# A change to a kernel

A Trainium2 kernel in raw Bass. Each change is traced through the code before it is run; then its result is given, and at the end why.

## The inputs

From the reference program:

~~~python
D_MODEL = 1024
BATCH = 1
SEQ = 256
DEPTH = 1
CHUNK = 64
LEFT_CHUNKS = 8
BAND = (LEFT_CHUNKS + 1) * CHUNK
N_HEADS = 8
HEAD_DIM = 64
ATTN_W = N_HEADS * HEAD_DIM
CONV_W = D_MODEL // 2
CONV_K = 3
MAX_REL_PAST = 256
NUM_REL = (CHUNK - 1) + MAX_REL_PAST + 1
PLE_DIM = 256
N_GROUPS = 4
EXPERTS_PER_GROUP = 8
N_EXPERTS = N_GROUPS * EXPERTS_PER_GROUP
TOP_K = 2
D_EXPERT = 512
BLK = 128
EPS = 1e-6
IN_WIDTHS = [ATTN_W, ATTN_W, ATTN_W, CONV_W, CONV_W, CONV_W, D_MODEL, D_MODEL]
IN_TOTAL = sum(IN_WIDTHS)
SPLITS = [int(v) for v in np.cumsum(IN_WIDTHS)[:-1]]
MEM_LEN = 256
NEG_INF = -1e30
BIG = 1e30
GLA_HEADS = 4
GLA_DK = 64
GLA_DV = 128
GLA_RANK = 16
GLA_TAU = 16.0
GLA_CHUNK = 64
NSA_HEADS = 8
NSA_KV_GROUPS = 2
NSA_HPG = NSA_HEADS // NSA_KV_GROUPS
NSA_DH = 64
CMP_BLOCK = 32
CMP_STRIDE = 16
CMP_HIDDEN = 128
SLC_BLOCK = 64
SLC_TOPK = 16
WINDOW = 512
Q_BLOCK = 128
REL_BUCKETS = 32
REL_MAX_DIST = 2048
XA_HEADS = 4
XA_DH = D_MODEL // XA_HEADS
PEER_HEADS = 8
def setup_inputs(seed=0):
    out = dict(first_inputs(seed))
    for name, value in second_inputs(seed + 1).items():
        if name != "x":
            out[name + "_2"] = value
    return out
def setup_inputs(seed=0):
    import zlib
    import numpy as np
    out = dict(_drawn_inputs(seed))
    spreads = {}
    factors = {'g_q': 4.453,
     'g_k': 8.0,
     'b_group': 4.688,
     'b_router': 6.493,
     'g_ple': 6.606,
     'b_ple_gate': 5.897,
     'norm_mix_2': 2.733,
     'gla_gate_b_2': 2.753,
     'gla_out_norm_2': 4.922,
     'cmp_pos_k_2': 8.0,
     'norm_xattn_2': 8.0,
     'norm_mem_2': 8.0,
     'norm_ffn_2': 23.2,
     'norm_final_2': 7.609,
     'cmp_pos_v_2': 2.942}
    for name, (base, spread) in spreads.items():
        noise = np.random.default_rng([zlib.crc32(name.encode()), seed]).standard_normal(out[name].shape)
        drawn = base * np.exp(spread * noise) if base else spread * noise
        out[name] = jnp.asarray(drawn.astype(out[name].dtype))
    for name, factor in factors.items():
        out[name] = (out[name] * factor).astype(out[name].dtype)
    return out
~~~

## The kernel

This version passes the check below. Parts that the changes do not touch are left out, as marked.

~~~python
from contextlib import ExitStack
import numpy as np
import concourse.bass as bass
from concourse import mybir
F32 = mybir.dt.float32
F32R = mybir.dt.float32r
U32 = mybir.dt.uint32
ALU = mybir.AluOpType
ACT = mybir.ActivationFunctionType
X = mybir.AxisListType.X
P = 128
T = 256
TT = T // P
D = 1024
KT = D // P
# ... lines 16 to 18 left out
DH = 64
REL = 320
EXPERTS = 32
GROUPS = 4
PER_GROUP = EXPERTS // GROUPS
FF = 512
FT = FF // P
SLOTS = 64
BATCH = 4
BATCHES = EXPERTS // BATCH
# ... lines 29 to 40 left out
TOPK = 16
NKEYS = 128
RING = 6
SLOT = KT * 512
# ... lines 45 to 69 left out
def weight_slots(w):
    def cols(name, a, b):
        return w[name][0].rearrange("(k p) n -> p k n", p=P)[:, :, a:b]
    def pairs(name):
        return [[(0, cols(name, 512 * j, 512 * j + 512))] for j in range(2)]
    first = [[(0, cols("w_in", 512 * j, 512 * j + 512))] for j in range(10)]
    first += [[(0, cols("w_pa", 512 * j, 512 * j + 512)), (SLOT // 2, cols("w_pc", 512 * j, 512 * j + 512))]
              for j in range(2)]
    first += pairs("w_o")
    later = pairs("w_ple_gate") + [[(0, cols("w_ple_proj", 0, D))]]
    later += [[(0, cols("w_in_2", a, b))] for a, b in
# ... lines 81 to 84 left out
def build(nc, w, buckets, out):
    with ExitStack() as ctx:
# ... lines 87 to 89 left out
        def S(name):
            if name not in sems:
                sems[name] = ctx.enter_context(nc.semaphore(name))
            return sems[name]
        bank = [ctx.enter_context(nc.psum_tensor(f"bank{i}", [P, 512], F32)) for i in range(8)]
# ... lines 95 to 102 left out
        h = sb("h", [P, TT, D])
# ... lines 104 to 120 left out
        gatew = sb("gatew", [P, TT, EXPERTS])
# ... lines 122 to 141 left out
        slot = [arena[:, SLOT * r:SLOT * (r + 1)] for r in range(RING)]
# ... lines 143 to 155 left out
        xn = scratch(0, TT, D)
# ... lines 157 to 168 left out
        cin = scratch(B0, 4, T + 2)
        mT = scratch(B0 + 5120, KT, T)
        wgr = scratch(B0, KT, 36)
        silu_h = scratch(B0 + 512, FT, T)
        hidT = scratch(B0 + 2048, FT, T)
        def part(name, at, *shape):
            return nc.alloc_sbuf_tensor_at(name, [P, *shape], F32R, offset=at)
        def scratch_part(name, at, *shape):
            return part(name, arena_at + 4 * (SCR + at), *shape)
        M0 = B0 + 512
        picked = scratch(M0, TT, EXPERTS)
        place = scratch(M0 + 64, TT, EXPERTS + 2)
        row_w = scratch(M0 + 136, 1)
        fold = scratch(M0 + 160, SLOTS)
        xn_lo = scratch_part("xn_lo", 0, TT, D)
        a1 = scratch(2048, FF)
        a3 = scratch(2560, FF)
        hidP = scratch_part("hidP", B0, FT, 2, SLOTS)
        xn_hi = scratch_part("xn_hi", M0 + 256, TT, D)
        pick = part("pick", small_at, 2, TT, BATCH, 2 * SLOTS)
        pickT = scratch_part("pickT", M0 + 2304, TT, P)
        gathP = scratch_part("gathP", M0 + 2560, 2, BATCH, KT, 2 * SLOTS)
        hid = scratch(M0 + 10752, FT * SLOTS)
        out_hi = scratch_part("out_hi", M0 + 11008, D)
        out_lo = scratch_part("out_lo", M0 + 12032, D)
        PORTIONS, HI_BUFS = 6, 3
        w_hi = scratch_part("w_hi", M0 + 15104, 2, 4, 512)
        hi_buf = [scratch_part(f"w_hi_{r}", M0 + 13056 + 2048 * r, 4, 512) for r in range(HI_BUFS)]
        slot_lo = [part(f"slot_lo_{r}", arena_at + 4 * SLOT * r, SLOT) for r in range(RING)]
        nT_hi = scratch_part("nT_hi", 0, KT, T)
        nT_lo = part("nT_lo", nT_at, KT, T)
        w_in_hi = scratch_part("w_in_hi", B0 + 3072, 2, KT, T)
        w_in2_hi = [scratch_part("w_in2_hi_0", B0 + 7680, KT, T), scratch_part("w_in2_hi_1", B0 + 14336, KT, T)]
        log_tmp = scratch(2048, 2, T)
        gain_row = scratch(M0 + 9216, D)
        def portion_of(ring, e, g):
            v = ring[(MOE_AT + 3 * e + g // 2) % RING]
            if g < 4:
                return v[:, 2048 * (g % 2):2048 * (g % 2) + 2048].rearrange("p (k n) -> p k n", n=512)
# ... lines 208 to 215 stand in the diff
        def wait_portion(eng, e, g):
            if g < 4:
                eng.wait_ge(S("w13_used"), 4 * e + g + 1)
            else:
                eng.wait_ge(S("w2_used"), 2 * e + g - 3)
        def wait_lo(eng, e, g):
            eng.wait_ge(S("w_lo"), turn_of[e, g] + 1)
        def pick_of(e, t):
            return pick[:, e // BATCH % 2, t, e % BATCH, :]
        p_tok = scratch(B0, TT, 256)
        pT = scratch(B0 + 512, 2, T)
        gate_t = scratch(B0 + 1024, TT, D)
        gqkT = scratch(B0, 4, T)
        gv = scratch(B0 + 1024, TT, 512)
        gr = scratch(B0 + 2048, TT, 512)
        loga = scratch(B0 + 3072, 2, T)
        bcum = scratch(B0 + 3584, 2, T)
        nqT = scratch(B0 + 4096, 4, T)
        kvT = scratch(B0 + 5120, 4, T)
        v_sw = scratch(B0 + 6144, 2, TT, P)
        dupT = scratch(B0 + 6656, 4, T)
        catT = scratch(B0 + 7680, KT, T)
        q_dec = scratch(B0 + 9728, 2, T)
        gla_a = scratch(B0 + 10240, GLA_HEADS, 2, T)
        diag = scratch(B0 + 12288, NSUB, SUB, SUB)
        k_dec = scratch(0, 2, 2, T)
        o_gla = scratch(1024, TT, 512)
        cmp_w1 = scratch(B0 + 10240, 2, SUB, P)
        cmp_in = scratch(B0 + 14336, 2, SUB, 2, N_CMP)
        bias_sw = scratch(B0 + 10240, HEADS, T)
        bias_c = scratch(B0 + 12288, HEADS, T)
        dist_oh = scratch(B0 + 9728, T)
        dist_row = scratch(B0 + 10240, TAB)
        mem_tok = scratch(B0, TT, D)
        xkT = scratch(B0 + 2048, KT, T)
        xv = scratch(B0 + 4096, TT, D)
        xqT = scratch(B0 + 6144, KT, T)
        xoT = scratch(B0 + 8192, KT, T)
        TABLE = NKEYS * T
        gtab = piece(0, NKEYS, T)
        PR = 4
        down = [piece(TABLE + D * r, D) for r in range(PR)]
        DT = TABLE + PR * D
# ... lines 259 to 267 left out
        u_hi = part("u_hi", arena_at + 4 * (TABLE + 2048), 2, D)
        u_lo = part("u_lo", arena_at + 4 * (TABLE + 4096), 2, D)
        up = [piece(TABLE + 6144 + D * r, D) for r in range(PR)]
# ... lines 271 to 287 left out
        gfin = scratch(B0, D)
        iota16 = iota[:, 0:TOPK]
        first, later = weight_slots(w)
        NF = len(first)
        MOE_AT, LATE_AT = NF, NF + 3 * EXPERTS
        landed = [S(f"slot_landed_{r}") for r in range(RING)]
        split_slots = [n for n, pieces in enumerate(first) if len(pieces) > 1]
        def slot_ready(eng, n, i=0):
            extra = sum(1 for m in split_slots if m % RING == n % RING and m <= n)
            eng.wait_ge(landed[n % RING], i * 16 + 16 * (n // RING + 1 + extra))
        def slot_view(n, kt, width):
            return slot[n % RING][:, 0:kt * width].rearrange("p (k n) -> p k n", n=width)
# ... lines 300 to 471 left out
        def norm_act(act, chain, tag, src):
            for t in range(TT):
                chain(nc.scalar.activation(xn[:, t, :], src[:, t, :], ACT.Square, accum_out=stat[:, 0, t:t + 1]))
            nc.scalar.activation(stat[:, 1, :], stat[:, 0, :], ACT.Sqrt, bias=eps[:, 0:1],
                                 scale=1.0 / D).then_inc(S("norm_rms"), 1)
# ... lines 477 to 502 left out
        def project_T(pe, tag, wv, kt, c0, cols, src):
            b = tile_bank(pe, tag)
            for k in range(kt):
                mm = nc.tensor.matmul(b[0:cols, 0:T], lhsT=wv[:, k, c0:c0 + cols], rhs=src[:, k, :],
                                      start=k == 0, stop=k == kt - 1)
            mm.then_inc(S("tile_done"), 1)
        def project_tok(pe, tag, wv, kt, c0, cols, t, src, bias=None):
            b = tile_bank(pe, tag)
            if bias is not None:
                nc.tensor.matmul(b[:, 0:cols], lhsT=ones[0:1, :], rhs=bias, start=True, stop=False)
            for k in range(kt):
                mm = nc.tensor.matmul(b[:, 0:cols], lhsT=src[:, k, P * t:P * t + P], rhs=wv[:, k, c0:c0 + cols],
# ... lines 515 to 530 left out
        def layer_part(p, n, half, which):
            if which == "hi":
                if n < MOE_AT:
# ... lines 534 to 537 left out
            ring = (slot if which == "whole" else slot_lo)[n % RING]
            return ring[:, :].rearrange("p (k n) -> p k n", n=512)[:, :, T * half:T * half + T]
        def layer_hi(act, p, n, half):
            if p - 2 in portion_done:
                act.wait_ge(*portion_done[p - 2])
            slot_ready(act, n)
            nc.scalar.copy(layer_part(p, n, half, "hi"), layer_part(p, n, half, "whole")).then_inc(S("layer_hi"), 1)
        def layer_act(act, tag, read, before=None):
# ... lines 546 to 622 left out
        def residual_pe(pe, tag, at, src):
            for j in range(2):
                slot_ready(pe, at + j)
# ... lines 626 to 636 left out
        def toeplitz(tensor, offset, step, rows, heads, pitch, width):
            return bass.AP(tensor=tensor, offset=offset, ap=[[step, rows], [pitch, heads], [1, width]])
        block = ctx.enter_context(nc.Block())
        @block.tensor
        def _(pe):
# ... lines 642 to 668 left out
            for s in range(10, 12):
                slot_ready(pe, s)
# ... lines 671 to 685 left out
            pe.wait_ge(S("router_in"), 16 * 4)
            for t in range(TT):
                project_tok(pe, ("router", t), wgr, KT, 0, 36, t, nT, br36[0:1, :])
            pe.wait_ge(S("picked_ready"), 1)
            b = bank[0]
            nc.tensor.matmul(b[:, 0:EXPERTS], lhsT=earlier[:, :], rhs=picked[:, 0, :], start=True, stop=True)
            nc.tensor.matmul(b[:, 64:64 + EXPERTS], lhsT=earlier[:, :], rhs=picked[:, 1, :], start=True, stop=False)
            nc.tensor.matmul(b[:, 64:64 + EXPERTS], lhsT=ones[:, :], rhs=picked[:, 0, :], start=False, stop=True)
            nc.tensor.matmul(b[:, 128:128 + EXPERTS], lhsT=ones[:, :], rhs=picked[:, 0, :], start=True, stop=False)
            nc.tensor.matmul(b[:, 128:128 + EXPERTS], lhsT=ones[:, :], rhs=picked[:, 1, :], start=False,
                             stop=True).then_inc(S("rows_counted"), 1)
            phase_end(pe, "pe")
            phases["routed"] = phases["pe"]
            def gather(g, k):
                pe.wait_ge(S("pick_ready"), g + 1)
                if KT * g + k:
                    pe.wait_ge(S("gath_read"), KT * g + k)
                for x, xp in enumerate((xn_hi, xn_lo)):
                    for t in range(TT):
                        mm = nc.tensor.matmul(bank[0][:, T * x:T * x + T], lhsT=xp[:, t, P * k:P * k + P],
                                              rhs=pick[:, g % 2, t, :, 0:SLOTS], start=t == 0, stop=t == TT - 1)
                mm.then_inc(S("gathered"), 1)
            def portion(e, g, dst, stationary):
                pe.wait_ge(S("w_hi"), turn_of[e, g] + 1)
                for k in range(4):
                    nc.tensor.matmul(dst, lhsT=stationary(k), rhs=hi_of(e, g)[:, k, :],
                                     start=k == 0 and g in (0, 2, 4, 5), stop=False)
                wait_lo(pe, e, g)
                for k in range(4):
                    mm = nc.tensor.matmul(dst, lhsT=stationary(k), rhs=portion_of(slot_lo, e, g)[:, k, :], start=False,
                                          stop=k == 3 and g in (1, 3, 4, 5))
                mm.then_inc(S("w13_used" if g < 4 else "w2_used"), 1)
            def hidden(e, g):
                if g == 0:
                    pe.wait_ge(S("gath_read"), KT * (e // BATCH + 1))
                if e >= 2 and g % 2 == 0:
                    pe.wait_ge(S("out_lo"), 2 * (e - 2) + g // 2 + 1)
                portion(e, g, bank[2 + g // 2][:, :],
                        lambda k: gathP[:, e // BATCH % 2, e % BATCH, 4 * (g % 2) + k, :])
# ... lines 725 to 731 stand in the diff
                for x, (v, name) in enumerate(((a1, "a1_ready"), (a3, "a3_ready"))):
                    pe.wait_ge(S(name), e + 1)
                    for f in range(FT):
                        mm = nc.tensor.matmul(bank[1][:, T * x + SLOTS * f:T * x + SLOTS * f + SLOTS],
                                              lhsT=v[:, P * f:P * f + P], rhs=fold, start=True, stop=True)
                mm.then_inc(S("folded"), 1)
            def scatter(e, t):
                pe.wait_ge(S("out_lo"), 2 * e + 2)
                pe.wait_ge(S("turned_pick"), e + 1)
                for half in range(2):
                    for op in (out_hi, out_lo):
                        mm = nc.tensor.matmul(bank[4 + 2 * t + half][:, :], lhsT=pickT[:, t, :],
                                              rhs=op[:, 512 * half:512 * half + 512], start=e == 0 and op is out_hi,
                                              stop=e == EXPERTS - 1 and op is out_lo, skip_group_check=True)
                mm.then_inc(S("scattered"), 1)
            def turn_pick(e):
                pe.wait_ge(S("hid_ready"), e + 1)
                for t in range(TT):
                    nc.tensor.transpose(bank[1][:, P * (t + 1):P * (t + 2)], pick_of(e, t).bitcast(F32), ident[:, :])
                for t in range(TT):
                    mm = nc.tensor.matmul(bank[1][:, 0:1], lhsT=pick_of(e, t).bitcast(F32), rhs=gatew[:, t, e:e + 1],
                                          start=t == 0, stop=t == TT - 1)
                mm.then_inc(S("pick_turned"), 1)
            over = pe.value_load(overfull[0:1, 0:1], min_val=0, max_val=1)
            with pe.If(over < 1):
                for k in range(KT):
                    gather(0, k)
                for e in range(EXPERTS):
                    hidden(e, 0)
                    hidden(e, 1)
                    if e >= 2:
                        scatter(e - 2, 0)
                    hidden(e, 2)
                    if e >= 2:
                        scatter(e - 2, 1)
                    hidden(e, 3)
                    if e:
                        turn_pick(e - 1)
                        expert_rows(e - 1, 0)
# ... lines 771 to 777 left out
                for t in range(TT):
                    scatter(EXPERTS - 2, t)
                turn_pick(EXPERTS - 1)
                for half in range(2):
                    expert_rows(EXPERTS - 1, half)
                for t in range(TT):
                    scatter(EXPERTS - 1, t)
            with pe.Else():
                with pe.Fori(0, EXPERTS // 2) as i:
                    for j in range(2):
                        n = MOE_AT + 3 * j
                        slot_ready(pe, n, i)
                        slot_ready(pe, n + 1, i)
                        w1v, w3v = slot_view(n, KT, FF), slot_view(n + 1, KT, FF)
                        for f in range(FT):
                            pe.wait_ge(S("moe_hidden"), i * (2 * FT) + (FT * j + f + 1))
# ... lines 794 to 800 left out
                        slot_ready(pe, n + 2, i)
                        w2v = slot_view(n + 2, FT, D)
                        pe.wait_ge(S("moe_hidden"), i * (2 * FT) + FT * (j + 2))
                        for c in range(4):
                            t, half = c // 2, c % 2
                            pe.wait_ge(S("moe_added"), i * 8 + (4 * j + c + 1))
                            for f in range(FT):
                                mm = nc.tensor.matmul(bank[4 + c][:, :], lhsT=hidT[:, f, P * t:P * t + P],
                                                      rhs=w2v[:, f, 512 * half:512 * half + 512],
                                                      start=f == 0, stop=f == FT - 1)
                            mm.then_inc(S("moe_out"), 1)
                        pe.drain().then_inc(S("w2_used"), 2)
# ... lines 813 to 822 left out
            for j in range(2):
                n = LATE_AT + j
                slot_ready(pe, n)
# ... lines 826 to 831 left out
            slot_ready(pe, n)
            for j in range(2):
                for t in range(TT):
                    project_tok(pe, ("ple", j, t), slot_view(n, 2, D), 2, 512 * j, 512, t, pT)
# ... lines 836 to 840 left out
            slot_ready(pe, n)
# ... lines 842 to 844 left out
            slot_ready(pe, n + 1)
# ... lines 846 to 892 left out
            for u in range(NSUB):
                for c in range(2):
                    pe.wait_ge(S("k_dec_ready"), 2 * u + c + 1)
                    for r in range(2):
                        rows = slice(DH * r, DH * r + DH)
                        for st in range(1 if u < NSUB // 2 else 2):
                            mm = nc.tensor.matmul(bank[2 * c + r][:, T * st + SUB * u:T * st + SUB * u + SUB],
                                                  lhsT=k_dec[rows, u % 2, c, P * st:P * st + P],
                                                  rhs=q_dec[rows, c, SUB * u:SUB * u + SUB], start=True, stop=True)
                    mm.then_inc(S("k_dec_used"), 1)
            for n in range(4):
                c, part = n // 2, n % 2
                pe.wait_ge(S("diag_ready"), n + 1)
                for r in range(2):
                    rows = slice(DH * r, DH * r + DH)
                    dv = diag[rows, 8 * part:8 * part + 8, :, :].rearrange("p u t j -> p (u t) j")
                    for j in range(SUB):
                        mm = nc.tensor.matmul(bank[4 + 2 * c + r][:, P * part:P * part + P], lhsT=modmask[rows, SUB - 1 - j:SUB - 1 - j + P],
# ... lines 911 to 960 left out
            for t in range(TT):
                for q in range(4):
                    for x in range(4):
                        hp = 2 * (4 * (q % 2) + x) + q // 2
                        rows = slice(DH * (hp % 2), DH * (hp % 2) + DH)
                        mm = nc.tensor.matmul(bank[4 * t + q][:, P * x:P * x + P],
                                              lhsT=pqT[rows, hp // 2, P * t:P * t + P], rhs=skT[rows, hp // 2, :],
# ... lines 968 to 1032 left out
        def _(act):
            chain = Chain(act, S("act_chain"))
            for name, rows in ROWS:
# ... lines 1036 to 1038 left out
                act.dma_start(vrows[COL[name]:COL[name] + rows, :], src).then_inc(S("vrows_landed"), 16)
# ... lines 1040 to 1073 left out
            nc.scalar.activation(qk_stat[:, 1, :], qk_stat[:, 0, :], ACT.Sqrt, bias=eps[:, 0:1],
                                 scale=1.0 / DH).then_inc(S("qk_rms"), 1)
            act.wait_ge(S("bias1_in"), 32)
            phase_end(act, "act")
            attention_act(act, ATT1, units_block1())
            phase_end(act, "act")
            phase_end(act, "act")
            act.dma_start(wgr[:, :, 0:4], w["w_group"][0].rearrange("(k p) n -> p k n", p=P)).then_inc(S("router_in"), 16)
            act.dma_start(wgr[:, :, 4:36], w["w_router"][0].rearrange("(k p) n -> p k n", p=P)).then_inc(S("router_in"), 16)
            act.dma_start(br36[0:1, 0:4], w["b_group"]).then_inc(S("router_in"), 16)
            act.dma_start(br36[0:1, 4:36], w["b_router"]).then_inc(S("router_in"), 16)
            act.dma_start(gain_row[:, :], w["g_ffn"][0].partition_broadcast(P)).then_inc(S("gain_in"), 16)
            norm_act(act, chain, "ffn", h)
            for t in range(TT):
                b = tile_in(act, ("router", t))
                nc.scalar.copy(logit[:, t, 0:36], b[:, 0:36]).then_inc(S("tile_read"), 1)
            act.wait_ge(S("tile_read"), tile_no[("router", 1)] + 1)
            act.sem_inc(S("logits"), 1)
            act.wait_ge(S("group_shifted"), 1)
            for t in range(TT):
                nc.scalar.activation(route[:, t, 12:16], route[:, t, 12:16], ACT.Exp,
                                     accum_out=route[:, t, 16:17]).then_inc(S("group_exp"), 1)
            act.wait_ge(S("second_gap"), 1)
            nc.scalar.activation(route[:, :, 18:19], route[:, :, 18:19], ACT.Exp).then_inc(S("second_exp"), 1)
            act.wait_ge(S("xn_gained"), TT)
            nc.scalar.copy(xn_hi[:, :, :], xn[:, :, :]).then_inc(S("xn_hi"), 1)
            phase_end(act, "act")
            over = act.value_load(overfull[0:1, 0:1], min_val=0, max_val=1)
            def weight_hi(n):
                if n >= len(moe_order):
                    return
                e, g = moe_order[n]
                slot_ready(act, MOE_AT + 3 * e + g // 2)
                if n >= HI_BUFS:
                    wait_portion(act, *moe_order[n - HI_BUFS])
                nc.scalar.copy(hi_of(e, g), portion_of(slot, e, g)).then_inc(S("w_hi"), 1)
            def gather_out(g, k):
                act.wait_ge(S("gathered"), KT * g + k + 1)
                nc.scalar.copy(gathP[:, g % 2, :, k, :].rearrange("p e (x s) -> p x e s", x=2),
                               bank[0][:, :].rearrange("p (x e s) -> p x e s", x=2, e=BATCH)).then_inc(S("gath_read"), 1)
            def rows_hi(e, half):
                wait_portion(act, e, 4 + half)
# ... lines 1116 to 1123 stand in the diff
                    act.wait_ge(S("scattered"), 2 * e)
                    act.wait_ge(S("out_lo"), 2 * e)
                nc.scalar.copy(row_w[:, :], bank[1][:, 0:1])
                nc.scalar.copy(pickT[:, :, :].rearrange("p t s -> p (t s)"), bank[1][:, P:3 * P]).then_inc(
                    S("turned_pick"), 1)
            def half_out(e, x):
                wait_portion(act, e, 2 * x + 1)
                if e:
                    act.wait_ge(S("folded"), e)
                nc.scalar.copy((a1, a3)[x], bank[2 + x][:, :]).then_inc(S(("a1_ready", "a3_ready")[x]), 1)
            with act.If(over < 1):
                for n in range(HI_BUFS):
                    weight_hi(n)
                for k in range(KT):
                    gather_out(0, k)
                for e in range(EXPERTS):
                    n = turn_of[e, 0] + HI_BUFS
                    weight_hi(n)
                    half_out(e, 0)
                    weight_hi(n + 1)
                    weight_hi(n + 2)
                    half_out(e, 1)
                    if e:
                        pick_out(e - 1)
# ... lines 1148 to 1163 stand in the diff
                    act.wait_ge(S("hid_ready"), e + 1)
                    if e:
                        wait_portion(act, e - 1, 5)
                    nc.scalar.copy(hidP[:, :, 0, :], hid.rearrange("p (f s) -> p f s", f=FT)).then_inc(S("hid_hi"), 1)
                pick_out(EXPERTS - 1)
                for half in range(2):
                    rows_hi(EXPERTS - 1, half)
            with act.Else():
                with act.Fori(0, EXPERTS // 2) as i:
                    for j in range(2):
                        for f in range(FT):
                            act.wait_ge(S("moe_products"), i * (2 * FT) + (FT * j + f + 1))
                            act.wait_ge(S("moe_hidden"), i * (2 * FT) + (FT * j + f + 1))
                            nc.scalar.activation(silu_h[:, f, :], bank[f][:, 0:T], ACT.Silu).then_inc(S("moe_silu"), 1)
            phase_end(act, "act")
            act.dma_start(brow[0:1, 0:D], w["b_ple_gate"]).then_inc(S("ple_in"), 16)
            act.dma_start(p_tok[:, :, :], w["p"][0, 0].rearrange("(t p) d -> p t d", p=P)).then_inc(S("ple_in"), 16)
            norm_act(act, chain, "ple", h)
            act.wait_ge(S("p_turned"), 1)
            nc.scalar.copy(pT[:, :, :].rearrange("p k t -> p (k t)"), bank[0][:, :]).then_inc(S("pT_ready"), 1)
            for j in range(2):
                for t in range(TT):
                    b = tile_in(act, ("gate", j, t))
                    nc.scalar.activation(gate_t[:, t, 512 * j:512 * j + 512], b[:, :], ACT.Sigmoid).then_inc(
                        S("tile_read"), 1)
            act.wait_ge(S("tile_read"), tile_no[("gate", 1, 1)] + 1)
            act.sem_inc(S("gate_ready"), 1)
            act.dma_start(w_glr[:, :, :], w["w_in_2"][0].rearrange("(k p) n -> p k n", p=P)[:, :, 1536:1552]).then_inc(
                S("late_in"), 16)
            act.dma_start(gate_w2[:, :], w["gla_gate_w2_2"][0]).then_inc(S("late_in"), 16)
            for s, name in enumerate(("k", "v")):
                act.dma_start(cmp_w2[:, s, :], w[f"cmp_{name}_w2_2"][0]).then_inc(S("late_in"), 16)
                act.dma_start(pos_rows[:, s, :], w[f"cmp_pos_{name}_2"][0].rearrange("(i a) d -> i (a d)", a=2)).then_inc(
                    S("late_in"), 16)
            phase_end(act, "act")
            for s, name in enumerate(("k", "v")):
                act.dma_start(cmp_w1[:, s, :, :], w[f"cmp_{name}_w1_2"][0].rearrange("(i p) n -> p i n", p=P)).then_inc(
                    S("cmp_w1_in"), 16)
            norm_act(act, chain, "mix2", h)
# ... lines 1203 to 1217 left out
            def read_in2(q):
                if q < 2:
                    for m in (2 * q, 2 * q + 1):
                        b = tile_in(act, ("gqk", m))
                        nc.scalar.activation(gqkT[:, m, :], b[:, 0:T], ACT.Copy, scale=0.125 if m < 2 else 1.0).then_inc(
# ... lines 1223 to 1228 left out
                if q in (3, 5):
                    s = q // 2 - 1
                    for t in range(TT):
                        b = tile_in(act, ("gvr", s, t))
                        nc.scalar.activation((gv, gr)[s][:, t, :], b[:, :], (ACT.Copy, ACT.Silu)[s]).then_inc(
                            S("tile_read"), 1)
                if q >= 6:
                    for m in (2 * q - 12, 2 * q - 11):
                        b = tile_in(act, ("nq", m))
                        nc.scalar.activation(nqT[:, m, :], b[:, 0:T], ACT.Copy, scale=0.125).then_inc(S("tile_read"), 1)
# ... lines 1239 to 1242 left out
            chain(nc.scalar.activation(tmp, tmp, ACT.Exp, scale=-1.0))
# ... lines 1244 to 1261 left out
            for u in range(NSUB):
                for c in range(2):
                    act.wait_ge(S("k_diff"), 2 * u + c + 1)
                    nc.scalar.activation(k_dec[:, u % 2, c, :], k_dec[:, u % 2, c, :], ACT.Exp, scale=-1.0).then_inc(
# ... lines 1266 to 1274 left out
            nc.scalar.activation(gla_stat[:, 1, :], gla_stat[:, 0, :], ACT.Sqrt, bias=eps[:, 0:1],
                                 scale=1.0 / P).then_inc(S("gla_rms"), 1)
# ... lines 1277 to 1299 left out
            def read_xq(q):
                for m in (2 * q, 2 * q + 1):
                    b = tile_in(act, ("xq", m))
                    nc.scalar.activation(xqT[:, m, :], b[:, 0:T], ACT.Copy, scale=1.0 / 16).then_inc(S("tile_read"), 1)
# ... lines 1304 to 1375 left out
        def _(dve):
# ... lines 1377 to 1425 left out
            chain(nc.vector.memset(route[:, :, 4:8], NEG))
            chain(nc.vector.tensor_copy(route[:, :, 0:4], logit[:, :, 0:4]))
            for t in range(TT):
                chain(nc.vector.max(top8[:, t, 0:8], route[:, t, 0:8]))
                chain(nc.vector.max_index(idx8[:, t, 0:8], top8[:, t, 0:8], route[:, t, 0:8]))
            chain(nc.vector.tensor_copy(idx8f[:, :, 0:8], idx8[:, :, 0:8]))
            for t in range(TT):
                r = route[:, t, :]
                chain(nc.vector.tensor_scalar(r[:, 12:16], r[:, 0:4], top8[:, t, 0:1], None, ALU.subtract))
                chain(nc.vector.tensor_scalar(r[:, 8:12], iota[:, 0:4], idx8f[:, t, 0:1], None, ALU.is_equal))
                chain(nc.vector.tensor_scalar(r[:, 20:24], r[:, 8:12], -1.0, -NEG, ALU.add, ALU.mult))
                chain(nc.vector.tensor_tensor(r[:, 24:56].rearrange("p (g e) -> p g e", g=GROUPS),
                                              logit[:, t, 4:36].rearrange("p (g e) -> p g e", g=GROUPS),
                                              spread(r[:, 20:24], PER_GROUP), ALU.add))
                chain(nc.vector.max(top8[:, t, 8:16], r[:, 24:56]))
                chain(nc.vector.max_index(idx8[:, t, 8:16], top8[:, t, 8:16], r[:, 24:56]))
                chain(nc.vector.tensor_tensor(r[:, 18:19], top8[:, t, 9:10], top8[:, t, 8:9], ALU.subtract))
            chain(nc.vector.tensor_copy(idx8f[:, :, 8:16], idx8[:, :, 8:16]))
            dve.sem_inc(S("group_shifted"), 1)
            dve.sem_inc(S("second_gap"), 1)
            dve.wait_ge(S("group_exp"), TT)
            dve.wait_ge(S("second_exp"), 1)
            for t in range(TT):
                r = route[:, t, :]
                chain(nc.vector.reciprocal(r[:, 17:18], r[:, 16:17]))
                chain(nc.vector.tensor_scalar(r[:, 19:20], r[:, 18:19], 1.0, None, ALU.add))
                chain(nc.vector.reciprocal(r[:, 19:20], r[:, 19:20]))
                chain(nc.vector.tensor_tensor(r[:, 56:57], r[:, 19:20], r[:, 17:18], ALU.mult))
                chain(nc.vector.tensor_tensor(r[:, 57:58], r[:, 56:57], r[:, 18:19], ALU.mult))
                chain(nc.vector.tensor_scalar(gatew[:, t, :], iota[:, 0:EXPERTS], idx8f[:, t, 8:9], r[:, 56:57],
                                              ALU.is_equal, ALU.mult))
                chain(nc.vector.tensor_scalar(r[:, 24:56], iota[:, 0:EXPERTS], idx8f[:, t, 9:10], r[:, 57:58],
                                              ALU.is_equal, ALU.mult))
                chain(nc.vector.tensor_tensor(gatew[:, t, :], gatew[:, t, :], r[:, 24:56], ALU.add))
                chain(nc.vector.tensor_scalar(picked[:, t, :], iota[:, 0:EXPERTS], idx8f[:, t, 8:9], None, ALU.is_equal))
                chain(nc.vector.scalar_tensor_tensor(out=picked[:, t, :], in0=iota[:, 0:EXPERTS],
                                                     scalar=idx8f[:, t, 9:10], in1=picked[:, t, :],
                                                     op0=ALU.is_equal, op1=ALU.add))
            dve.sem_inc(S("picked_ready"), 1)
# ... lines 1465 to 1470 stand in the diff
                chain(nc.vector.scalar_tensor_tensor(out=pl, in0=bank[0][:, 64 * t:64 * t + EXPERTS], scalar=1.0,
                                                     in1=picked[:, t, :], op0=ALU.add, op1=ALU.mult))
                chain(nc.vector.tensor_scalar(pl, pl, -1.0, None, ALU.add))
            chain(nc.vector.tensor_reduce(fullest[:, :], bank[0][:, 128:128 + EXPERTS], X, ALU.max))
            chain(nc.vector.tensor_scalar(overfull[:, :], fullest[:, :], float(SLOTS), None, ALU.is_gt))
            def one_hots(g):
                for x in range(2):
                    ins = nc.vector.tensor_tensor(
                        pick[:, g % 2, :, :, SLOTS * x:SLOTS * x + SLOTS],
                        iota[:, 0:SLOTS].unsqueeze(1).unsqueeze(1).to_broadcast([P, TT, BATCH, SLOTS]),
                        spread(place[:, :, BATCH * g:BATCH * g + BATCH], SLOTS), ALU.is_equal)
                ins.then_inc(S("pick_ready"), 1)
            one_hots(0)
            one_hots(1)
            nc.vector.tensor_tensor(fold, ident[:, 0:SLOTS], ident[:, SLOTS:P], ALU.add)
            dve.wait_ge(S("xn_hi"), 1)
            nc.vector.tensor_tensor(xn_lo[:, :, :], xn[:, :, :], xn_hi[:, :, :].bitcast(F32), ALU.subtract)
            dve.sem_inc(S("moe_hidden"), FT)
            dve.sem_inc(S("moe_added"), 4)
            phase_end(dve, "dve")
            over = dve.value_load(overfull[0:1, 0:1], min_val=0, max_val=1)
            def weight_lo(n):
                if n >= len(moe_order):
                    return
                e, g = moe_order[n]
                dve.wait_ge(S("w_hi"), n + 1)
                nc.vector.tensor_tensor(portion_of(slot_lo, e, g), portion_of(slot, e, g), hi_of(e, g).bitcast(F32),
# ... lines 1498 to 1506 stand in the diff
                for e in range(EXPERTS):
                    n = turn_of[e, 0] + 1
                    weight_lo(n)
                    weight_lo(n + 1)
                    weight_lo(n + 2)
                    weight_lo(n + 3)
                    if e and e % BATCH == 0 and e // BATCH + 1 < BATCHES:
                        dve.wait_ge(S("pick_turned"), e)
                        one_hots(e // BATCH + 1)
# ... lines 1516 to 1529 stand in the diff
                for c in range(4):
                    hs = h[:, c // 2, 512 * (c % 2):512 * (c % 2) + 512]
                    nc.vector.tensor_tensor(hs, hs, bank[4 + c][:, :], ALU.add)
            with dve.Else():
                with dve.Fori(0, EXPERTS // 2) as i:
                    for j in range(2):
                        for f in range(FT):
                            dve.wait_ge(S("moe_silu"), i * (2 * FT) + (FT * j + f + 1))
                            dve.wait_ge(S("moe_added"), i * 8 + (4 * j + 4))
                            nc.vector.tensor_tensor(hidT[:, f, :], silu_h[:, f, :], bank[f][:, T:2 * T],
                                                    ALU.mult).then_inc(S("moe_hidden"), 1)
                        for c in range(4):
                            t, half = c // 2, c % 2
                            dve.wait_ge(S("moe_out"), i * 8 + (4 * j + c + 1))
                            hs = h[:, t, 512 * half:512 * half + 512]
                            nc.vector.scalar_tensor_tensor(out=hs, in0=bank[4 + c][:, :],
                                                           scalar=gatew[:, t, bass.ds(i * 2 + j, 1)], in1=hs,
                                                           op0=ALU.mult, op1=ALU.add).then_inc(S("moe_added"), 1)
            phase_end(dve, "dve")
            norm_dve(dve, chain, "ple", h, "g_ple")
            dve.wait_ge(S("gate_ready"), 1)
            for j in range(2):
                for t in range(TT):
                    b = tile_in(dve, ("ple", j, t))
                    g = gate_t[:, t, 512 * j:512 * j + 512]
                    hs = h[:, t, 512 * j:512 * j + 512]
                    nc.vector.tensor_tensor(g, g, b[:, :], ALU.mult).then_inc(S("tile_read"), 1)
                    dve.wait_ge(S("tile_read"), tile_no[("ple", j, t)] + 1)
                    nc.vector.tensor_tensor(hs, hs, g, ALU.add)
            phase_end(dve, "dve")
            norm_dve(dve, chain, "mix2", h, "norm_mix_2")
            layer_dve(dve, "mix2", ("glr", 0))
            dve.wait_ge(S("log_part"), 1)
            chain(nc.vector.tensor_scalar(loga[:, :, :], loga[:, :, :], 0.0, None, ALU.min))
            chain(nc.vector.tensor_tensor(loga[:, :, :], loga[:, :, :], log_tmp, ALU.subtract))
            chain(nc.vector.tensor_scalar(loga[:, :, :], loga[:, :, :], 0.5 / 16.0, None, ALU.mult))
            for c in range(2):
                nc.vector.tensor_tensor_scan(bcum[:, c, :], loga[:, c, :], loga[:, c, :], 0.0, ALU.add, ALU.add)
# ... lines 1568 to 1572 left out
            for s in range(2):
                for g in range(2):
                    for half in range(2):
                        rows = slice(DH * half, DH * half + DH)
                        kv = bank[s][rows, T * g:T * g + T].rearrange("p (n a) -> p a n", a=CMP_STRIDE)
                        for far in range(2):
                            ins = nc.vector.tensor_tensor(
                                cmp_in[rows, s, 8 * far:8 * far + 8, g, :], kv[:, half::2, far:far + N_CMP],
                                spread(posT[rows, s, 8 * far:8 * far + 8], N_CMP), ALU.add)
# ... lines 1582 to 1700 left out
            def key_indices(n):
# ... lines 1702 to 1707 left out
                part_of = slice(2 * TOPK * g, 2 * TOPK * g + 2 * TOPK)
                e = eq[:, n % 2, :, :, :].rearrange("p h k j -> p (h k) j")
                chain(nc.vector.tensor_tensor(e, spread(cabf[:, a, t, part_of], TOPK),
# ... lines 1711 to 1716 left out
                chain(nc.vector.tensor_reduce(fin3[:, a, t, part_of], e, X, ALU.add))
# ... lines 1718 to 1828 left out
        def _(sp):
            def load(n, pieces):
                if n >= RING:
# ... lines 1832 to 1834 left out
                    else:
                        e, kind = (m - MOE_AT) // 3, (m - MOE_AT) % 3
                        wait_portion(sp, e, 2 * kind + 1)
                for at, src in pieces:
                    kt, width = src.shape[1], src.shape[2]
                    dst = slot[n % RING][:, at:at + kt * width].rearrange("p (k n) -> p k n", n=width)
# ... lines 1841 to 1848 left out
            for j in range(6):
                load(MOE_AT + j, [(0, tabs[j % 3][j // 3])])
            with sp.Fori(1, EXPERTS // 2) as i:
                for j in range(6):
                    if j % 3 < 2:
                        sp.wait_ge(S("w13_used"), i * 8 + (4 * (j // 3 - 2) + 2 * (j % 3) + 2))
                    else:
                        sp.wait_ge(S("w2_used"), i * 4 + (2 * (j // 3 - 2) + 2))
                    src = tabs[j % 3][bass.ds(i * 2 + j // 3, 1)].rearrange("e p k n -> p (e k) n")
                    dst = slot[(MOE_AT + j) % RING].rearrange("p (k n) -> p k n", n=src.shape[2])
                    sp.dma_start(dst, src).then_inc(landed[(MOE_AT + j) % RING], 16)
# ... lines 1860 to 1885 left out
def kernel(**inputs):
# ... lines 1887 to 1890 left out
    for name in _INS:
        a = np.ascontiguousarray(inputs[name])
        if name == "peer_down_2":
            a = np.ascontiguousarray(a.reshape(NKEYS, P, KT, P).transpose(0, 3, 2, 1)).reshape(NKEYS, P, D)
# ... lines 1895 to 1897 left out
    out = nc.dram_tensor("out_0_dram", (1, T, D), F32, kind="ExternalOutput").ap()
# ... lines 1899 to 1901 left out
~~~

## The check

Each version is built for the chip and then run in the instruction-level simulator with its race detector on. The run must end, and the outputs must be finite and agree with the reference within bounds. A version can fail by a data race, a semaphore race, a deadlock, NaN or inf, wrong values, a read of memory that it has not written, or a refusal by the build. The simulator fills memory that was never written with NaN and refuses most reads of bytes that still belong to an earlier tile.

## Change 1, to the kernel above

~~~diff
--- before.py
+++ after.py
@@ -208,8 +208,8 @@
             return v[:, :].rearrange("p (k n) -> p k n", n=D)[:, :, 512 * (g % 2):512 * (g % 2) + 512]
         moe_order = [(0, g) for g in range(4)]
         for e in range(1, EXPERTS):
-            moe_order += [(e, g) for g in range(4)] + [(e - 1, 4), (e - 1, 5)]
-        moe_order += [(EXPERTS - 1, 4), (EXPERTS - 1, 5)]
+            moe_order += [(e, g) for g in range(4)] + [(e - 1, 4)]
+        moe_order += [(EXPERTS - 1, 4)]
         turn_of = {portion: n for n, portion in enumerate(moe_order)}
         def hi_of(e, g):
             return hi_buf[turn_of[e, g] % HI_BUFS][:, :, :]
@@ -725,7 +725,14 @@
             def expert_rows(e, half):
                 pe.wait_ge(S("hid_lo"), e + 1)
                 pe.wait_ge(S(("a1_ready", "a3_ready")[half]), min(e + 2, EXPERTS))
-                portion(e, 4 + half, bank[2 + half][:, :], lambda f: hidP[:, f, :, :].rearrange("p a s -> p (a s)"))
+                if half == 0:
+                    portion(e, 4, bank[2][:, :], lambda f: hidP[:, f, :, :].rearrange("p a s -> p (a s)"))
+                    return
+                slot_ready(pe, MOE_AT + 3 * e + 2)
+                for f in range(FT):
+                    mm = nc.tensor.matmul(bank[3][0:SLOTS, :], lhsT=hid[:, SLOTS * f:SLOTS * f + SLOTS],
+                                          rhs=portion_of(slot, e, 5)[:, f, :], start=f == 0, stop=f == FT - 1)
+                mm.then_inc(S("w2_used"), 1)
             def fold_halves(e):
                 if e:
                     pe.wait_ge(S("turned_pick"), e)
@@ -1116,8 +1123,9 @@
                 act.wait_ge(S("turned_pick"), e + 1)
                 if e:
                     act.wait_ge(S("scattered"), 2 * e)
-                nc.scalar.activation(out_hi[:, 512 * half:512 * half + 512], bank[2 + half][:, :], ACT.Copy,
-                                     scale=row_w[:, 0:1]).then_inc(S("out_hi"), 1)
+                rows = P if half == 0 else SLOTS
+                nc.scalar.activation(out_hi[0:rows, 512 * half:512 * half + 512], bank[2 + half][0:rows, :], ACT.Copy,
+                                     scale=row_w[0:rows, 0:1]).then_inc(S("out_hi"), 1)
             def pick_out(e):
                 act.wait_ge(S("pick_turned"), e + 1)
                 if e:
@@ -1148,16 +1156,16 @@
                     weight_hi(n + 3)
                     if e:
                         rows_hi(e - 1, 0)
-                        weight_hi(n + 4)
                         rows_hi(e - 1, 1)
                     ahead = e // BATCH + 1 < BATCHES
                     if ahead:
                         gather_out(e // BATCH + 1, 2 * (e % BATCH))
                     if e:
-                        weight_hi(n + 5)
+                        weight_hi(n + 4)
                     act.wait_ge(S("folded"), e + 1)
                     if e:
                         act.wait_ge(S("hid_lo"), e)
+                        wait_portion(act, e - 1, 5)
                     nc.scalar.activation(hid, bank[1][:, 0:T], ACT.Silu).then_inc(S("silu_ready"), 1)
                     if ahead:
                         gather_out(e // BATCH + 1, 2 * (e % BATCH) + 1)
@@ -1465,6 +1473,9 @@
             dve.wait_ge(S("gain_in"), 16)
             for t in range(TT):
                 nc.vector.tensor_tensor(xn[:, t, :], xn[:, t, :], gain_row[:, :], ALU.mult).then_inc(S("xn_gained"), 1)
+            chain(nc.vector.memset(a1, 0.0))
+            for part_of in (out_hi, out_lo):
+                nc.vector.tensor_copy(part_of[SLOTS:P, 512:D], a1[SLOTS:P, :])
             dve.wait_ge(S("rows_counted"), 1)
             for t in range(TT):
                 pl = place[:, t, 0:EXPERTS]
@@ -1498,9 +1509,10 @@
                                         ALU.subtract).then_inc(S("w_lo"), 1)
             def rows_lo(e, half):
                 dve.wait_ge(S("out_hi"), 2 * e + half + 1)
-                cols = slice(512 * half, 512 * half + 512)
-                nc.vector.scalar_tensor_tensor(out=out_lo[:, cols], in0=bank[2 + half][:, :], scalar=row_w[:, 0:1],
-                                               in1=out_hi[:, cols].bitcast(F32), op0=ALU.mult,
+                cols, rows = slice(512 * half, 512 * half + 512), P if half == 0 else SLOTS
+                nc.vector.scalar_tensor_tensor(out=out_lo[0:rows, cols], in0=bank[2 + half][0:rows, :],
+                                               scalar=row_w[0:rows, 0:1],
+                                               in1=out_hi[0:rows, cols].bitcast(F32), op0=ALU.mult,
                                                op1=ALU.subtract).then_inc(S("out_lo"), 1)
             with dve.If(over < 1):
                 weight_lo(0)
@@ -1516,14 +1528,12 @@
                     if e:
                         weight_lo(n + 4)
                         rows_lo(e - 1, 0)
-                        weight_lo(n + 5)
                         rows_lo(e - 1, 1)
                     dve.wait_ge(S("silu_ready"), e + 1)
                     nc.vector.tensor_tensor(hid, hid, bank[1][:, T:2 * T], ALU.mult).then_inc(S("hid_ready"), 1)
                     dve.wait_ge(S("hid_hi"), e + 1)
                     nc.vector.tensor_tensor(hidP[:, :, 1, :], hid.rearrange("p (f s) -> p f s", f=FT),
                                             hidP[:, :, 0, :].bitcast(F32), ALU.subtract).then_inc(S("hid_lo"), 1)
-                weight_lo(len(moe_order) - 1)
                 for half in range(2):
                     rows_lo(EXPERTS - 1, half)
                 dve.wait_ge(S("scattered"), 2 * EXPERTS)
~~~

### Trace

1. Hunks in order.
   - `moe_order`: drops every `(e, 5)`, giving five turns per expert.
   - `expert_rows`, half 1: plain fp32 matmuls from `hid` and `slot` into `bank[3][0:SLOTS]`, still incrementing `w2_used`.
   - `rows_hi`: half 1 handles 64 rows.
   - Act loop: `weight_hi(n + 4)` moves after `rows_hi(e - 1, 1)`, `n + 5` goes, and a `wait_portion(act, e - 1, 5)` precedes the Silu that writes `hid`.
   - DVE routing: zeroes `a1` and copies its rows 64 to 127 into columns 512 to 1023 of `out_hi` and `out_lo`.
   - `rows_lo`: half 1 handles 64 rows.
   - DVE loop: `weight_lo(n + 5)` and the final `weight_lo(len(moe_order) - 1)` are dropped.

2. Turn numbers. Turns 0 to 3 are (0,0..3). For e >= 1, `turn_of[e,0]` = 5e-1, followed by (e,1..3) and then (e-1,4). The last entry, (31,4), is turn 159, so the length is 160. Any use of `(e,5)` through `turn_of` would be a KeyError. `portion`, `hi_of` and `wait_lo` are now called only with g up to 4, and `wait_portion(…, 5)` does arithmetic only.

3. Does Act issue every turn once and in order? The preamble issues 0, 1, 2. At e=0, n=3 and turns 3, 4, 5, 6 go out. At e=1, n=7 gives 7 to 11; at e=2, n=12 gives 12 to 16. At e=31, n=157 gives 157, 158, 159, and 160 onward return at the length test. The sequence has no gap or repeat.

4. The same for DVE. Turn 0 comes first, then e=0 gives 1 to 4. At e=1, n=5 gives 5 to 8 and `n + 4`=9. At e=2, n=10 continues. At e=31, n=155 gives 155 to 158 and then 159. The removed tail call would have repeated 159, so its removal matches.

5. Can the new order deadlock? Take middle e with t=5e-1.
   - Act's turn t+3, (e,3), waits for (e,0).
   - Turn t+4, (e-1,4), waits for (e,1).
   - Turn t+5, now (e+1,0), waits for (e,2).
   - `half_out(e,1)` waits for (e,3).
   - Turn t+6 waits for (e,3).
   - Turn t+7, after both `rows_hi`, waits for (e-1,4), which `rows_hi(e-1,0)` already required.

   PE's hidden(e,2) needs `w_lo` for t+2, which DVE issues ahead of t+5. It also needs `out_lo` at 2(e-2)+2, which comes from the previous iteration. DVE's turn t+5 needs Act's t+5, which stands before `half_out(e,1)` and does not depend on DVE's `rows_lo(e-1,·)`. No cycle follows.

6. Do earlier weight requests outrun the ring? Turn t+5 needs load 3(e+1). SP loads in order; load 3e+2 must first see (e-2,5), `w2_used` 2(e-2)+2, reached in PE's iteration e-1. Loads 3e+3 and 3e+4 wait for (e-1,1) and (e-1,3), both past. At e=31, turn 159 waits for (31,2) and load 95, which waits for (29,5). Both arrive.

7. The high buffers. Turn 159 uses buffer 0, last held by turn 156, (31,2). Its `w13_used` follows the `w_lo` wait inside `portion`, so both the PE and the DVE readers have finished. The modulo-3 logic holds for this order, in which PE consumes by turn.

8. Is the second half of W2 still whole? `weight_lo` overwrites `slot_lo` in place, but for g=4 only columns 0:512 of each 1024-wide row. PE reads columns 512:1024 through `slot`, after `slot_ready(pe, MOE_AT + 3 * e + 2)`. SP reloads that slot only after `wait_portion(sp, e, 5)`, `w2_used` >= 2e+2, incremented by the new final matmul. Its bytes are ordered at both ends.

9. Operands. `hid` is [128, 256] with block f at 64f, K=128 and M=64; rhs is 512 columns and the output is [64, 512], one bank. `slot` and `hid` are F32, since `slot_view` feeds plain matmuls with `hidT` in the other branch. The contraction index is p within block f on both sides, as `(k p) n -> p k n` loads it. `start` at f=0 clears and overwrites the quadrants of rows 0 to 63.

10. `hid` reuse. PE waits for `hid_lo` e+1, which follows `hid_ready`. Its next writer, Silu(e+1), waits for `w2_used` >= 2e+2, the new read's completion; matmuls complete in program order per the Trainium skill (TensorE). DVE's multiply follows `silu_ready`. Write after read is closed.

11. Bank 3. The write waits for `a3_ready` min(e+2, 32), so Act has read a3 of the next expert. `rows_hi(e,1)` waits for portion 5, `rows_lo` waits for `out_hi`, and hidden(e+2,2) waits for `out_lo` 2e+2. Rows 64 to 127 of the bank hold old a3 data, but both readers now stop at row 64. hidden restarts the bank with g=2.

12. Scatter still contracts over 128 rows. For columns 512:1024, rows 64 to 127 must be zero. `out_hi` is M0+11008 to 12032 and `out_lo` runs to 13056. Neighbours: `hid` ends at 11008, `gathP` at 10752, `hi_buf` starts at 13056, `gain_row` is 9216 to 10240. Nothing printed rewrites those zero rows in the expert loop. Rows 0 to 63 carry the complete fp32 product, and hi plus lo restores it, so the sum is right.

13. Is the zeroing ordered? Could `tensor_copy` read a stale `a1`, given that the Trainium skill (VectorE) says DRAIN does not protect a same-engine read? The memset is wrapped in `chain`, whose body is not printed. Yet `dve.sem_inc(S("picked_ready"), 1)` directly after a chained write only makes sense if chain waits for completion. The copies themselves carry no increment. `fold` and `xn_lo` are likewise unsignalled before `phase_end(dve, "dve")` and read by PE afterwards, so that barrier, whose body is unseen, covers the copies.

14. Does `a1` cover something live? It is scratch 2048 to 2560; `xn` ends at 2048. `xn_hi` is at M0+256 and `gain_row` higher. Act first writes `a1` after its phase end. Lines 157 to 168 are left out, so a hidden name there cannot be excluded.

15. Types. `tensor_copy` from F32 to the F32R tile is a rounding producer, and no memset touches F32R. Both operands start at partition 64 in SBUF, the same quadrant. The loop name `part_of` does not hide `part`, and `key_indices` assigns its own local.

16. Other counters. `w_hi` and `w_lo` totals shrink. They advance only in the taken branch, so later absolute waits could not have relied on them. `w2_used` stays at 2 per expert in both branches. The fallback branch is otherwise untouched.

17. Weighing. No fault was found in values, turns or waits. The riskiest new access is the PE reading `hid` and the unsplit slot, closed by `wait_portion(act, e - 1, 5)` and SP's wait on portion 5. Residual doubt lies in the unseen chain, the phase barrier and the hidden scratch names. The forecast is a pass.

Verdict before the run: it passes the check (chance of passing: 87 in 100).

### Result

The version passed the check. It also gave the right result on a Trainium2 chip.

## Why change 1 passed

A near version failed with a data race:

~~~text
RaceCondition: Single-core race (core 0)
READ(slot_lo_1_62) without proper synchronization with prior op WRITE(slot_lo_1_62) which is DVE instruction #513, but this READ is only synchronized with DVE instructions through #512.
Prior Instruction I-15953 : DVE TensorTensor wait:S[w_hi]>=160 out=[dt.float32r@slot_lo_1_62_set:[[4096, 128], [1024, 4], [1, 512]]] in=[dt.float32@arena_set+4096:[[47360, 128], [1024, 4], [1, 512]], dt.float32@w_hi_0_58_set:[[2048, 128], [1, 2048]]] op=AluOpType.subtract  update:S[w_lo]++1
[cut]
~~~

From that version to this one:

~~~diff
--- before.py
+++ after.py
@@ -1535,5 +1535,4 @@
                     nc.vector.tensor_tensor(hidP[:, :, 1, :], hid.rearrange("p (f s) -> p f s", f=FT),
                                             hidP[:, :, 0, :].bitcast(F32), ALU.subtract).then_inc(S("hid_lo"), 1)
-                weight_lo(len(moe_order) - 1)
                 for half in range(2):
                     rows_lo(EXPERTS - 1, half)
~~~

The change passes because each turn in `moe_order` gets exactly one low-part subtraction. With `(e, 5)` gone there are 160 turns, numbered 0 to 159. In the DVE loop at e = 31, `n` is 155: four calls issue 155 to 158, and `weight_lo(n + 4)` issues 159, portion (31, 4). Nothing is left for a tail call, so the change drops it.

The near version kept `weight_lo(len(moe_order) - 1)`, which is `weight_lo(159)` again. The message fits. Its write waits for `S[w_hi]>=160`, reads `w_hi_0` (159 % 3 = 0), and writes `slot_lo_1`, the slot of load 14 + 95 = 109 (109 % 6 = 1). PE waits in `wait_lo` for `w_lo` at 160, which the first subtraction already supplies. DVE instruction #513 is therefore unordered with a read synchronized only through #512. The message does not name the reader; it is likely the matmul of portion (31, 4) over `slot_lo`.

The subtraction works in place, so a repeat could also leave the low part with the high part subtracted twice; that effect on values is not run. In the kernel before the change the tail call was the only issue of its last turn, (31, 5).

The rule comes from the code and the message: a semaphore count met by the first write orders nothing about a second write to the same bytes.

The trace in hindsight. The forecast was right. Step 4 decided it: DVE's e = 31 gives 155 to 158 and then 159, so a tail call would have repeated 159. 

Step 13 rested on the unseen bodies of `chain` and `phase_end`, and step 14 on left-out scratch names. The passing run settles these doubts for the simulator: the zero rows of `out_hi` and `out_lo` were ordered before the scatter, and zeroing `a1` broke nothing checked. The chip run gave the right result, but alone does not prove the ordering there.

To carry over. When entries leave a work list that an unrolled loop consumes by index offsets, enumerate the issued indices through the last trip and tail on every engine. Each in-place subtraction must be issued exactly once, because a repeat subtracts again, and a wait met by the first does not cover it.
